# A change to a kernel

A Trainium2 kernel in Tile for eight cores. Each change is traced through the code before it is run; then its result is given, and at the end why.

## The inputs

From the reference program:

~~~python
D_MODEL = 1024
BATCH = 1
SEQ = 256
DEPTH = 2
GLA_HEADS = 4
GLA_KEY = D_MODEL // 2
GLA_VAL = D_MODEL
GLA_DK = GLA_KEY // GLA_HEADS
GLA_DV = GLA_VAL // GLA_HEADS
GLA_GATE_RANK = 16
GLA_TAU = 16.0
GLA_CHUNK = 64
GLA_SPLITS = (GLA_KEY, GLA_KEY, GLA_VAL, GLA_VAL, GLA_GATE_RANK)
GLA_COLS = 2 * GLA_KEY + 2 * GLA_VAL + GLA_GATE_RANK
RWKV_DIM = D_MODEL // 2
RWKV_HEAD = 64
RWKV_HEADS = RWKV_DIM // RWKV_HEAD
RWKV_DECAY_RANK = 64
RWKV_A_RANK = 64
RWKV_G_RANK = 128
RWKV_SPLITS = (RWKV_DIM, RWKV_DECAY_RANK, RWKV_DIM, RWKV_DIM, RWKV_A_RANK, RWKV_G_RANK)
RWKV_COLS = 3 * RWKV_DIM + RWKV_DECAY_RANK + RWKV_A_RANK + RWKV_G_RANK
RWKV_LN_EPS = 64e-5
N_IN = GLA_COLS + RWKV_COLS + 2 * D_MODEL
FFN_DIM = ((8 * D_MODEL // 3 + 255) // 256) * 256
N_EXPERTS = 8
MOE_TOP_K = 2
MOE_FFN = 7 * D_MODEL // 2
N_DENSE = (DEPTH + 1) // 2
N_MOE = DEPTH // 2
NORM_EPS = 1e-6
kernel_name = 'hybrid_gla_rwkv7_moe_adaln'
~~~

The reference program's inputs, by name, type and shape, before any split over the cores:

~~~text
x: bfloat16 [1, 256, 1024]
c: bfloat16 [1, 1024]
w_ada: bfloat16 [2, 1024, 6144]
b_ada: bfloat16 [2, 6144]
ln1_g: bfloat16 [2, 1024]
ln2_g: bfloat16 [2, 1024]
w_in: bfloat16 [2, 1024, 6928]
gla_alpha_up: bfloat16 [2, 16, 512]
gla_alpha_b: bfloat16 [2, 512]
gla_norm_g: bfloat16 [2, 1024]
gla_w_o: bfloat16 [2, 1024, 1024]
rwkv_mu: bfloat16 [2, 1792]
rwkv_w0: bfloat16 [2, 512]
rwkv_w2: bfloat16 [2, 64, 512]
rwkv_a0: bfloat16 [2, 512]
rwkv_a2: bfloat16 [2, 64, 512]
rwkv_g2: bfloat16 [2, 128, 512]
rwkv_k_k: bfloat16 [2, 512]
rwkv_k_a: bfloat16 [2, 512]
rwkv_r_k: bfloat16 [2, 8, 64]
rwkv_lnx_g: bfloat16 [2, 512]
rwkv_lnx_b: bfloat16 [2, 512]
rwkv_w_o: bfloat16 [2, 512, 1024]
w_out: bfloat16 [2, 1024, 1024]
ffn_w1: bfloat16 [1, 1024, 2816]
ffn_w3: bfloat16 [1, 1024, 2816]
ffn_w2: bfloat16 [1, 2816, 1024]
moe_router: bfloat16 [1, 1024, 8]
moe_w1: bfloat16 [1, 8, 1024, 3584]
moe_w3: bfloat16 [1, 8, 1024, 3584]
moe_w2: bfloat16 [1, 8, 3584, 1024]
lnf_g: bfloat16 [1024]
~~~

## The kernel

This version passes the check below. Parts that the changes do not touch are left out, as marked.

~~~python
import math
from concourse import mybir, bass
from concourse.masks import make_identity
from concourse.kernels.custom_comms import mesh
A = mybir.AluOpType
F = mybir.ActivationFunctionType
BF = mybir.dt.bfloat16
F32 = mybir.dt.float32
HF = mybir.dt.float16
X = mybir.AxisListType.X
# ... lines 11 to 17 stand in the diff
    for n in ("ln1_g", "ln2_g", "gla_norm_g", "rwkv_w0", "rwkv_a0", "rwkv_k_k", "rwkv_k_a", "rwkv_lnx_g", "rwkv_lnx_b"):
        s[n] = (None, ALL)
    for n in ("rwkv_w2", "rwkv_a2", "rwkv_g2", "gla_w_o", "rwkv_w_o", "w_out", "ffn_w1", "ffn_w3", "ffn_w2"):
        s[n] = (None, None, ALL)
    s["x"] = (None, None, ALL)
# ... lines 23 to 30 left out
def kernel(tc, ins, outs):
    nc = tc.nc
    V, S, P, D, Q = nc.vector, nc.scalar, nc.gpsimd, nc.sync, nc.tensor
# ... lines 34 to 38 left out
    cst = tc.sbuf_pool(name="cst", bufs=1)
    wts = tc.sbuf_pool(name="wts", bufs=1)
    act = tc.sbuf_pool(name="act", bufs=1)
    psp = tc.psum_pool(name="psp", bufs=1)
    with cst as cst, wts as wts, act as act, psp as psp:
        cnt = [0]
# ... lines 45 to 51 stand in the diff
        def at(shape, dt, name, bufs=1, cls=CLS):
            n = math.prod(shape[1:]) * (4 if dt == F32 else 2)
            cnt[0] += 1
            for lim, tag, b in cls:
                if n <= lim:
                    return (act if cls is CLS else mix[0]).tile(shape, dt, name=f"{name}_{cnt[0]}", tag=tag, bufs=b)
# ... lines 58 to 61 left out
        with tc.manual_schedule(engines={mybir.EngineType.Activation, mybir.EngineType.PE, mybir.EngineType.Pool}):
            ident = cst.tile([128, 128], BF, name="ident")
            make_identity(nc, ident[:])
# ... lines 65 to 69 left out
            V.tensor_copy(identf[:], ident[:])
            ones_b = cst.tile([128, 128], BF, name="ones_b")
            V.memset(ones_b[:], 1.0)
            zb = cst.tile([128, 128], BF, name="zb")
            V.memset(zb[:], 0.0)
# ... lines 75 to 79 left out
            V.tensor_tensor(out=cen[:], in0=ident[:64, :64], in1=c64[:], op=A.subtract)
# ... lines 81 to 85 left out
            eps6 = cst.tile([128, 1], F32, name="eps6")
            eps5 = cst.tile([128, 1], F32, name="eps5")
            epsl = cst.tile([128, 1], F32, name="epsl")
            iota = cst.tile([128, 256], F32, name="iota")
# ... lines 90 to 96 left out
            V.memset(eps6[:], 1e-6)
            V.memset(eps5[:], 1e-5)
            V.memset(epsl[:], 64e-5 / 4096.0)
            def late_consts():
                for m, op, cm, st in ((mstr, A.is_gt, -1, 1), (minc, A.is_ge, -1, 1), (mlow, A.is_gt, 1, -1)):
                    P.memset(m[:], 1.0)
                    P.affine_select(out=m[:], in_=m[:], pattern=[[0, 2], [st, 128]], compare_op=op, fill=0.0, base=0, channel_multiplier=cm)
# ... lines 104 to 108 left out
                P.iota(iota[:], [[1, 256]], base=0, channel_multiplier=0, allow_small_or_imprecise_dtypes=True)
# ... lines 110 to 115 left out
            def after(x, y, sync=True):
                c = mybir.DependencyClass.Sync if sync else mybir.DependencyClass.NoSync
                tc.add_manual_dep(x.ins, y.ins.name, mybir.DependencyInfo(c, mybir.DependencyReason.DATA), reason="order")
# ... lines 119 to 125 left out
            def vload(g, name, src, n, w=128, c0=0, new=True, eng=None):
# ... lines 127 to 130 left out
                (eng or P).dma_start(out=vrs[g][r:r + n, c0:c0 + w], in_=src)
            def bada(g, l, q, eng):
                vload(g, f"bada{l}", ins["b_ada"][l].rearrange("(s c) -> s c", s=6)[:, bass.ds(q * 128, 128)], 6, eng=eng)
            S.preload_act_table_set("exp_and_others")
# ... lines 135 to 140 left out
            for nm, parts in MU:
                c0 = 0
                for i, (o, dyn, w) in enumerate(parts):
                    sl = bass.ds(ppid * 64 + o, w) if dyn else slice(o, o + w)
                    vload(1, "mu" + nm, ins["rwkv_mu"][:, sl], 2, w, c0, i == 0)
                    c0 += w
            for nm in ("k_k", "w0", "a0"):
                vload(1, nm, ins["rwkv_" + nm][:, :], 2, 64)
            def late_q():
                def add(name, src, w):
# ... lines 151 to 153 left out
                    queue.append(lambda: (vrs[3][r:r + 2, 0:w], src))
                for nm in ("k_a", "lnx_g", "lnx_b"):
                    add(nm, ins["rwkv_" + nm][:, :], 64)
# ... lines 157 to 162 left out
            rtb = cst.tile([128, 8], BF, name="rtb")
            queue = []
            issued = []
            def pump(n, gate=None, depth=4):
                for _ in range(min(n, len(queue))):
                    dst, src = queue.pop(0)()
                    i = D.dma_start(out=dst, in_=src)
                    if issued:
                        after(i, issued[-1], False)
                    if gate is not None:
                        after(i, gate)
                        gate = None
                    if len(issued) >= depth and dst.free_size() > 128:
                        after(i, issued[-depth])
                    issued.append(i)
            wada = [None, None]
            ada_r = {}
            def ada_q(ss):
                def mk(s_):
                    def f():
                        if wada[0] is None:
                            wada[0] = wts.tile([128, 8, 2, 128], BF, name="wada0", tag="moe", bufs=NM)
# ... lines 185 to 187 left out
            def ada_block_q(l, i, base, n):
                def mk(h):
                    def f():
                        if (l, i) not in ada_r:
                            ada_r[l, i] = wts.tile([128, 8, 128 * n], BF, name=f"wadr{l}{i}", tag="moe", bufs=NM)
# ... lines 193 to 195 left out
            def small_q():
                queue.append(lambda: (vrs[2][0:6, :], ins["b_ada"][1].rearrange("(s c) -> s c", s=6)[:, bass.ds(spid * 128, 128)]))
                queue.append(lambda: (vrs[2][6:7, :], ins["lnf_g"][:].unsqueeze(0)))
                queue.append(lambda: (rtb[:], ins["moe_router"][0]))
            win = [None, None]
            WCOL = {"k": (64, 3088 + 576, 64, 64), "r": (0, 3088, 64, 64), "wd": (192, 3088 + 512, 0, 64), "v": (128, 3088 + 1088, 64, 64),
                    "ad": (384, 3088 + 1600, 0, 64), "gd": (256, 3088 + 1664, 0, 128), "pa": (448, 3072, 0, 16),
                    "q": (512, 0, -128, 128), "kg": (640, 512, -128, 128), "vg": (768, 1024, 128, 128), "pg": (896, 2048, 128, 128),
                    "ga": (1024, 4880, 128, 128), "gb": (1152, 5904, 128, 128)}
            WA = ("k", "r", "wd", "v", "ad", "pa", "gd")
            WB = ("ga", "gb", "pg", "vg", "kg", "q")
            def win_q(l, names):
                def mk(nm, h):
                    def f():
                        if win[l] is None:
                            win[l] = wts.tile([128, 8, 1280], BF, name=f"win{l}", tag="win")
                        d0, s0, mul, w = WCOL[nm]
# ... lines 213 to 216 left out
                for nm in names:
                    queue.extend([mk(nm, 0), mk(nm, 1)] if l == 1 and WCOL[nm][3] == 128 else [mk(nm, None)])
            lw = [{}, {}]
            LW = {"w2": ([64, 64], lambda l: ins["rwkv_w2"][l]), "a2": ([64, 64], lambda l: ins["rwkv_a2"][l]),
                  "g2": ([128, 64], lambda l: ins["rwkv_g2"][l]), "aup": ([16, 128], lambda l: ins["gla_alpha_up"][l]),
                  "wo": ([128, 8, 128], lambda l: ins["gla_w_o"][l].rearrange("(p k) c -> p k c", k=8)),
                  "rwo": ([128, 4, 128], lambda l: ins["rwkv_w_o"][l].rearrange("(p k) c -> p k c", k=4)),
                  "wout": ([128, 8, 128], lambda l: ins["w_out"][l].rearrange("(p k) c -> p k c", k=8))}
            def lw_q(l, names):
# ... lines 226 to 232 stand in the diff
            MT = [(0, 128), (128, 128), (256, 96)]
            fw = {}
            def ffn_q():
                def one(nm):
                    def f(h):
                        def g():
                            if nm not in fw:
                                fw[nm] = wts.tile([128, 8, 352], BF, name="f" + nm, tag="moe", bufs=NM)
                            return fw[nm][:, 4 * h:4 * h + 4, :], ins["ffn_" + nm][0].rearrange("(k p) c -> p k c", p=128)[:, 4 * h:4 * h + 4, :]
                        return g
                    return [f(0), f(1)]
                def two(j, m0, M):
                    def f():
                        if "w2" not in fw:
                            fw["w2"] = wts.tile([128, 3, 8, 128], BF, name="fw2", tag="moe", bufs=NM)
# ... lines 248 to 251 left out
            mox, nmox = [None], [0]
            MSUB = 4
            def moe_src(n, fc, i):
                k0, kn = i * 8 // MSUB, 8 // MSUB
                if n == "w2":
                    src = ins["moe_w2"][0, 0][fc * 512:(fc + 1) * 512, :].rearrange("(f p) c -> p f c", p=128)
                    return slice(k0 // 2, (k0 + kn) // 2), src[:, k0 // 2:(k0 + kn) // 2, :]
                return slice(k0, k0 + kn), ins["moe_" + n][0, 0].rearrange("(k p) c -> p k c", p=128)[:, k0:k0 + kn, fc * 512:(fc + 1) * 512]
# ... lines 260 to 267 stand in the diff
                    def f():
                        if (n, fc) not in mw:
                            if fc == 2 and n != "w1":
                                t = wts.tile([128, 2, 8, 512], BF, name="mwin", tag="win")
                                mw["w3", fc], mw["w2", fc] = t[:, 0, :, :], t[:, 1, :, :].rearrange("p k c -> p (k c)").rearrange("p (f c) -> p f c", f=4)
                            else:
                                mw[n, fc] = moe_tile(n, fc)[:]
                        sl, src = moe_src(n, fc, i)
                        return mw[n, fc][:, sl, :], src
                    return f
                for n in ("w1", "w3", "w2"):
                    queue.extend(mk(n, i) for i in range(MSUB))
# ... lines 280 to 284 left out
            FREE = len(queue)
# ... lines 286 to 288 left out
            lw_q(0, ("wo", "rwo", "wout"))
# ... lines 290 to 296 left out
            N1 = len(queue) - FREE - N0 - N0W
            ada_block_q(1, 1, 384, 3)
            win_q(1, WB)
            N2 = len(queue) - FREE - N0 - N0W - N1
            lw_q(1, ("wo", "rwo", "wout"))
            N4 = 3 + 2 * MSUB
            N3 = 7 * MSUB
            for fc in range(7):
                moe_q(fc)
            pump(FREE)
            tabs = {}
            def columns(g):
                n = nrow[g]
                pv = ps()
                Q.matmul(pv[:, 0:n], lhsT=vrs[g][:n, :], rhs=ident[:n, :n], start=True, stop=True)
# ... lines 312 to 326 left out
            for t in range(2):
                Q.matmul(pxt[:, t * 128:(t + 1) * 128], lhsT=xtok[:, t, :], rhs=ident[:], start=True, stop=True)
# ... lines 329 to 333 left out
            S.activation(out=cth[:], in_=tabs[0]["vec"][:, 0:8], func=F.Tanh, scale=0.5)
            cact = cst.tile([128, 8], HF, name="cact")
            V.scalar_tensor_tensor(out=cact[:], in0=cth[:], scalar=1.0, in1=tabs[0]["hlf"][:, 0:8], op0=A.add, op1=A.mult)
            mod = cst.tile([128, 2, 6], F32, name="mod")
            def adaln_first():
                for s_ in (1, 0):
# ... lines 340 to 342 left out
                    V.tensor_scalar(out=mod[:, 0, s_:s_ + 1], in0=pm[:, 0:1], scalar1=vc("bada0", s_), scalar2=None, op0=A.add)
            def adaln_rest(l):
# ... lines 345 to 353 left out
                allgather(moA[:], mo[:], "R p f -> S p R f")
                g, r = row[f"bada{l}"]
                mv = moA[:].rearrange("p r s -> p (r s)").rearrange("p (s b) -> p s b", b=8)[:, :, bass.ds(vpid, 1)].rearrange("p s o -> p (s o)")
                V.tensor_tensor(out=mod[:, l, s0:6], in0=mv, in1=tabs[g]["vec"][:, r + s0:r + 6], op=A.add)
            gp = cst.tile([128, 4], F32, name="gp")
            gh = cst.tile([128, 4], F32, name="gh")
            def gains(l, i):
                s_, nm = ((1, "ln1"), (4, "ln2"))[i]
                V.scalar_tensor_tensor(out=gp[:, 2 * l + i:2 * l + i + 1], in0=mod[:, l, s_:s_ + 1], scalar=1.0, in1=vc(nm, l), op0=A.add, op1=A.mult)
            def gate_half(l):
                V.tensor_scalar(out=gh[:, 2 * l:2 * l + 1], in0=mod[:, l, 2:3], scalar1=0.5, scalar2=None, op0=A.mult)
            LN_SET, EXP_SET = "natural_log_exp_and_others", "exp_and_others"
            def allgather(dst, src, pat, sizes=None, stream=None):
                mesh.tile_mesh_allgather_device(tc, dst, src, pat, sizes, replica_groups=G8, stream=stream)
            NW = 19
            def rstd(xT, nm, nw=NW):
                sq = at([128, 256], BF, "sq", 2)
                S.activation(out=sq[:], in_=xT[:], func=F.Square)
                S.preload_act_table_set(LN_SET)
                p1 = ps()
                Q.matmul(p1[0:1, 0:256], lhsT=ones_b[:, 0:1], rhs=sq[:], start=True, stop=True)
# ... lines 375 to 377 left out
                allgather(ss8[:], ss[:], "R p f -> S (R p) f")
                warm(6)
                p2 = ps()
                Q.matmul(p2[:, 0:256], lhsT=k8[:], rhs=ss8[:], start=True, stop=True)
                warm(nw)
                lg = at([128, 256], F32, "lnms", 2)
                S.activation(out=lg[:], in_=p2[:, 0:256], func=F.Ln, bias=eps6[:, 0:1])
                rs = at([128, 256], F32, "rs", 2)
                S.activation(out=rs[:], in_=lg[:], func=F.Exp, scale=-0.5)
# ... lines 387 to 390 left out
            def normed(l, which, nw=NW):
                i = 2 * l + which
                rs = rstd(xT_cur[0], f"{l}{which}", nw)
                xg = at([128, 256], F32, "xg", 2)
                P.tensor_scalar(out=xg[:], in0=xT_cur[0][:], scalar1=gp[:, i:i + 1], scalar2=None, op0=A.mult)
                xs = at([128, 256], F32, "xs", 2)
                V.tensor_tensor(out=xs[:], in0=xg[:], in1=rs[:], op=A.mult)
                hm = at([128, 256], HF, "hm", 2)
                sh = mod[:, l, 3 * which:3 * which + 1]
                V.tensor_scalar(out=hm[:], in0=xs[:], scalar1=sh, scalar2=None, op0=A.add)
                return xs, hm, sh
            xT_cur = [xT]
            wz = cst.tile([128, 256], BF, name="wz")
            V.memset(wz[:], 0.0)
            def warm(n):
                p = ps()
                for _ in range(n):
                    Q.matmul(p[:, 0:256], lhsT=ident[:], rhs=wz[:], start=True, stop=True)
            ts = lambda j: slice(j * 128, (j + 1) * 128)
            def halves(t):
                return t.rearrange("p (j t) -> p j t", j=2)
            def chunks(t):
                return t.rearrange("p (c t) -> p c t", t=64)
            def mixer(l):
                w, d = win[l], lw[l]
                _, hm, _ = normed(l, 0)
                h = hT[0]
                allgather(h[:, :, H0:H0 + 256], hm[:], "R p f -> S p R f")
                S.preload_act_table_set(EXP_SET)
# ... lines 420 to 432 left out
                def shift_tmp(p, nm, M):
                    t = mt([128, 256], F32, "shtmp")
                    S.activation(out=t[:M], in_=p[:M, 1:257], func=F.Identity, scale=vc("mu" + nm, l, M, "omv"))
                    return t
                def shifted(o, p, t, nm, a, b):
                    V.scalar_tensor_tensor(out=o, in0=p[a:b, 0:256], scalar=vc("mu" + nm, l, b, "vec", a), in1=t[a:b, :], op0=A.mult, op1=A.add)
                p_rk, first = proj(0, 128)
                pump(N0 if l == 0 else N3, first)
# ... lines 441 to 446 left out
                S.activation(out=sqk[:], in_=kT[:], func=F.Square, scale=vc("k_k", l, 64))
# ... lines 448 to 455 left out
                if l == 0:
                    columns(3)
                    for i in range(2):
                        V.tensor_scalar(out=rkb[i][:], in0=ones_b[:64, :64], scalar1=vc("r_k", i, 64), scalar2=None, op0=A.mult)
                p_ad, _ = proj(384, 80)
                t3 = shift_tmp(p_ad, "ad", 64)
                p_gab = ps("pg")
                gproj(p_gab, 0, 1024)
                warm(3)
                pss = ps()
                for j in range(2):
                    Q.matmul(pss[:, j:j + 1], lhsT=sqk[:, ts(j)], rhs=ones_b[:64, 0:1], start=True, stop=True)
# ... lines 468 to 475 left out
                S.activation(out=thw[:], in_=pz[:64, 0:256], func=F.Tanh, scale=0.5, bias=vc("w0", l, 64, "hlf"))
# ... lines 477 to 486 left out
                S.activation(out=tha[:], in_=pza[:64, 0:256], func=F.Tanh, scale=0.5, bias=vc("a0", l, 64, "hlf"))
                pab = gt([16, 256], HF, "pab")
                S.activation(out=pab[:], in_=p_ad[64:80, 1:257], func=F.Copy)
# ... lines 490 to 492 left out
                S.activation(out=Lam, in_=chunks(cl[:]), func=F.Exp, scale=-KAP)
                iLam = mt([64, 256], F32, "iLam")
                S.activation(out=iLam[:], in_=cl[:], func=F.Exp, scale=KAP)
                V.tensor_tensor(out=dgi[:], in0=identf[:].unsqueeze(1).to_broadcast([128, 2, 128]),
                                in1=inv[:].unsqueeze(2).to_broadcast([128, 2, 128]), op=A.mult)
# ... lines 498 to 521 left out
                pz2 = ps("pg")
                Q.matmul(pz2[:, 0:256], lhsT=d["aup"][:], rhs=pab[:], start=True, stop=True)
                azb = gt([128, 256], F32, "azb")
                S.activation(out=azb[:], in_=pz2[:, 0:256], func=F.Abs, bias=vc("alb", l))
                p_g = ps("pg")
# ... lines 527 to 533 left out
                V.tensor_tensor(out=Y[:], in0=halves(pA[:, 0:256]), in1=mstr[:], op=A.mult)
# ... lines 535 to 559 left out
                def g1():
                    V.scalar_tensor_tensor(out=sil[:], in0=thp[:], scalar=1.0, in1=p_g[:, 0:256], op0=A.add, op1=A.mult)
                    lz = gt([128, 256], F32, "lz")
                    S.activation(out=lz[:], in_=ez[:], func=F.Ln, bias=1.0)
# ... lines 564 to 568 left out
                def g2():
                    eb = gt([128, 256], F32, "eb")
                    S.activation(out=eb[:], in_=G["bc"][:], func=F.Exp, scale=1.0 / 16.0)
                    ieb = gt([128, 256], F32, "ieb")
                    S.activation(out=ieb[:], in_=G["bc"][:], func=F.Exp, scale=-1.0 / 16.0)
# ... lines 574 to 576 left out
                    ebl = chunks(eb[:])[:, :, 63:64].to_broadcast([128, 4, 64])
# ... lines 578 to 581 left out
                def g3():
                    pat = ps("pg")
# ... lines 584 to 586 left out
                    V.tensor_tensor(out=att[:], in0=halves(pat[:, 0:256]), in1=minc[:], op=A.mult)
                    pvk = ps("pg")
                    for j in range(2):
                        Q.matmul(pvk[:, ts(j)], lhsT=vgT[:, ts(j)], rhs=ident[:], start=True, stop=True)
                    for j in range(2):
                        Q.matmul(pvk[:, 256 + j * 128:384 + j * 128], lhsT=G["kd"][:, ts(j)], rhs=ident[:], start=True, stop=True)
                    vk = gt([128, 4, 128], HF, "vk")
                    S.activation(out=vk[:].rearrange("p a t -> p (a t)"), in_=pvk[:], func=F.Copy)
                    G.update(att=att, vk=vk)
                def g4(n):
                    vk = G["vk"]
                    if n == 0:
                        G["pkv"] = [ps("pg"), ps("pg")]
# ... lines 600 to 610 left out
                    S.activation(out=gb[:], in_=gn[:], func=F.Copy)
                    G[n + 1] = gb
                def g5():
                    sqo = gt([128, 256], BF, "sqo")
                    pO = ps("pg")
# ... lines 616 to 622 left out
                def g5b():
                    pO, sqo = G["pO"], G["sqo"]
                    S.activation(out=sqo[:], in_=pO[:, 0:256], func=F.Square)
                    po1 = ps("pg")
                    Q.matmul(po1[0:1, 0:256], lhsT=ones_b[:, 0:1], rhs=sqo[:], start=True, stop=True)
# ... lines 628 to 630 left out
                    allgather(sso8[:], sso[:], "R p f -> S (R p) f")
# ... lines 632 to 634 left out
                def g6():
                    warm(12)
                    po2 = ps("pg")
                    Q.matmul(po2[:, 0:256], lhsT=sel8[:], rhs=G["sso8"][:], start=True, stop=True)
                    lno = gt([128, 256], F32, "lno")
                    S.activation(out=lno[:], in_=po2[:, 0:256], func=F.Ln, bias=eps5[:, 0:1])
                    rso = gt([128, 256], F32, "rso")
                    S.activation(out=rso[:], in_=lno[:], func=F.Exp, scale=-0.5)
# ... lines 643 to 645 left out
                    allgather(uaA[:], ua[:], "R (q k) t -> S (R q) k t", {"q": 16})
                    G["uaA"] = uaA
                LamL = Lam[:, :, 63:64].to_broadcast([64, 4, 64])
# ... lines 649 to 652 left out
                E = {}
                def e1():
# ... lines 655 to 657 left out
                    S.activation(out=E["gT"][:], in_=pg_[:64, 0:256], func=F.Copy)
                    pbk = ps()
                    for j in range(2):
                        Q.matmul(pbk[:, j * 128:j * 128 + 64], lhsT=bbar[:, ts(j)], rhs=ident[:64, :64], start=True, stop=True)
                        Q.matmul(pbk[:, j * 128 + 64:j * 128 + 128], lhsT=kbar[:, ts(j)], rhs=ident[:64, :64], start=True, stop=True)
                    BK = mt([128, 2, 2, 64], HF, "BK")
                    S.activation(out=BK[:].rearrange("p j a t -> p (j a t)"), in_=pbk[:, 0:256], func=F.Copy)
                    E["BK"] = BK
                def e2():
# ... lines 667 to 671 left out
                    V.tensor_tensor(out=E["RbT"][:], in0=halves(pA2[:, 0:256]), in1=minc[:], op=A.mult)
                    E["RkT"] = mt([128, 2, 128], HF, "RkT")
                    V.tensor_tensor(out=E["RkT"][:], in0=halves(pA2[:, 256:512]), in1=minc[:], op=A.mult)
# ... lines 675 to 681 left out
                def e0():
                    V.tensor_tensor(out=AkT[:], in0=halves(pK[:, 0:256]), in1=mstr[:], op=A.mult)
                    pR = ps()
                    for j in range(2):
                        Q.matmul(pR[:, j * 128:j * 128 + 64], lhsT=AR[:, j, 0, :], rhs=ident[:64, :64], start=True, stop=True)
                        Q.matmul(pR[:, j * 128 + 64:j * 128 + 128], lhsT=AkT[:, j, :], rhs=Vc[:, j, :], start=True, stop=True)
                    R = mt([128, 256], HF, "R")
                    S.activation(out=R[:], in_=pR[:, 0:256], func=F.Copy)
                    E["R"] = R
                def e6():
                    S.activation(out=thg[:], in_=gdT[:], func=F.Tanh, scale=0.5)
                    S.activation(out=thp[:], in_=p_g[:, 0:256], func=F.Tanh, scale=0.5)
                    S.preload_act_table_set(LN_SET)
                    P.tensor_scalar(out=sg[:], in0=thg[:], scalar1=0.5, scalar2=0.5, op0=A.mult, op1=A.add)
                def e7():
                    S.activation(out=vgT[:], in_=p_g[:, 256:512], func=F.Copy)
                    if l == 0:
                        pump(N0W)
# ... lines 700 to 705 left out
                def square(i):
# ... lines 707 to 714 left out
                    S.activation(out=Yn[:].rearrange("p j t -> p (j t)"), in_=pq[:, 256:512], func=F.Copy)
# ... lines 716 to 719 left out
                def apply(i):
                    pr_ = ps()
                    for j in range(2):
                        Q.matmul(pr_[:, ts(j)], lhsT=YX[i][0][:, j, :], rhs=E["R"][:, ts(j)], start=True, stop=True)
                    Rn = mt([128, 256], HF, "R")
                    V.tensor_tensor(out=Rn[:], in0=pr_[:, 0:256], in1=E["R"][:], op=A.add)
                    E["R"] = Rn
                square(0)
                warm(2)
                p_kq = G["p_kq"] = ps("pg")
# ... lines 730 to 735 left out
                warm(3)
# ... lines 737 to 742 left out
                warm(3)
# ... lines 744 to 747 left out
                warm(3)
# ... lines 749 to 753 left out
                warm(3)
# ... lines 755 to 760 left out
                warm(3)
                g3()
                apply(5)
                R = E["R"]
                Rv = R[:].rearrange("p (j a t) -> p j a t", j=2, a=2)
# ... lines 766 to 780 left out
                S.activation(out=Sb[1][:], in_=pH[0][:64, 0:64], func=F.Copy)
                Gm = mt([64, 2, 64], HF, "Gm")
                Hs = mt([64, 2, 64], F32, "Hs")
                for n in (1, 2):
# ... lines 785 to 787 left out
                    S.activation(out=Hs[:, n - 1, :], in_=pH[n % 2][:64, o:o + 64], func=F.Copy)
# ... lines 789 to 792 left out
                V.tensor_tensor(out=Qm[:], in0=halves(pQ[:64, 0:256]), in1=AR[:, :, 1, :], op=A.add)
# ... lines 794 to 809 left out
                S.activation(out=sqy[:], in_=pY[:64, 0:256], func=F.Square)
# ... lines 811 to 813 left out
                S.activation(out=lnv[:], in_=pvr[:64, 0:256], func=F.Ln, bias=epsl[:64, 0:1])
                rsd = mt([64, 256], F32, "rsd")
                S.activation(out=rsd[:], in_=lnv[:], func=F.Exp, scale=-0.5)
                y1 = mt([64, 256], F32, "y1")
                V.scalar_tensor_tensor(out=y1[:], in0=pY[:64, 0:256], scalar=vc("lnx_g", l, 64), in1=rsd[:], op0=A.mult, op1=A.mult)
                y2 = mt([64, 256], F32, "y2")
                V.tensor_tensor(out=y2[:], in0=y1[:], in1=E["bl"][:], op=A.add)
                ub = mt([64, 256], HF, "ub")
                V.tensor_tensor(out=ub[:], in0=y2[:], in1=E["gT"][:], op=A.mult)
                ubA = at([128, 4, 256], HF, "ubA")
# ... lines 824 to 830 stand in the diff
                mb = mt([128, 256], F32, "mb")
                V.scalar_tensor_tensor(out=mb[:], in0=tgb[:], scalar=1.0, in1=pyb[:, 0:256], op0=A.add, op1=A.mult)
                warm(13)
                pya = ps()
                for k in range(8):
                    Q.matmul(pya[:, 0:256], lhsT=d["wo"][:, k, :], rhs=uaA[:, k, :], start=k == 0, stop=k == 7)
# ... lines 837 to 841 left out
                allgather(mgA[:], mg[:], "R (q k) t -> S (R q) k t", {"q": 16})
                warm(24)
                pxo = ps()
                for k in range(8):
                    Q.matmul(pxo[:, 0:256], lhsT=d["wout"][:, k, :], rhs=mgA[:, k, :], start=k == 0, stop=k == 7)
# ... lines 847 to 852 stand in the diff
                allgather(h[:, :, H0:H0 + 256], hm[:], "R p f -> S p R f")
                S.preload_act_table_set(EXP_SET)
                acs = []
                first = None
                for j, (m0, M) in enumerate(MT):
                    p1, p3 = ps(), ps()
                    for pp, nm in ((p1, "w1"), (p3, "w3")):
                        for k in range(8):
                            i = Q.matmul(pp[:M, 0:256], lhsT=fw[nm][:, k, m0:m0 + M], rhs=h[:, k, H0:H0 + 256], start=k == 0, stop=k == 7)
                            first = first or i
                    if j == 0:
                        pump(N2, None, 2)
                    th = at([128, 256], F32, "fth", 2)
                    S.activation(out=th[:M], in_=p1[:M, 0:256], func=F.Tanh, scale=0.5)
                    u = at([128, 256], F32, "fu", 2)
                    V.scalar_tensor_tensor(out=u[:M], in0=th[:M], scalar=1.0, in1=p1[:M, 0:256], op0=A.add, op1=A.mult)
                    a = at([128, 256], HF, "fa", 3)
                    V.scalar_tensor_tensor(out=a[:M], in0=p3[:M, 0:256], scalar=0.5, in1=u[:M], op0=A.mult, op1=A.mult)
                    aA = at([128, 8, 256], HF, f"faA{j}")
                    allgather(aA[:M], a[:M], "R p f -> S p R f", None, "b" if j == 1 else None)
# ... lines 873 to 881 stand in the diff
                for j, (m0, M) in enumerate(MT):
                    for k in range(8):
                        Q.matmul(p[:, 0:256], lhsT=fw["w2"][:M, j, k, :], rhs=acs[j][:M, k, :], start=j == 0 and k == 0, stop=j == 2 and k == 7)
                xn = at([128, 256], F32, "xT", 2)
                V.scalar_tensor_tensor(out=xn[:], in0=p[:, 0:256], scalar=mod[:, l, 5:6], in1=xT_cur[0][:], op0=A.mult, op1=A.add)
# ... lines 887 to 921 stand in the diff
                m1 = mx[:, :, 0:1].rearrange("p t o -> p (t o)")
                m2 = mx[:, :, 1:2].rearrange("p t o -> p (t o)")
                dd = at([128, 2, 2], F32, "dd")
                V.tensor_tensor(out=dd[:, 0, :], in0=m2, in1=m1, op=A.subtract)
                V.tensor_tensor(out=dd[:, 1, :], in0=le[:], in1=m1, op=A.subtract)
                sel = at([128, 2], F32, "sel")
                V.tensor_tensor(out=sel[:], in0=le[:], in1=m2, op=A.is_ge)
                selb = at([128, 2], BF, "selb")
                V.tensor_copy(selb[:], sel[:])
                pp0, pp1 = ps("pg"), ps("pg")
                Q.matmul(pp0[:, 0:1], lhsT=ustr[:], rhs=selb[:, 0:1], start=True, stop=True)
                Q.matmul(pp1[:, 0:1], lhsT=ones_b[:], rhs=selb[:, 0:1], start=True, stop=False)
                Q.matmul(pp1[:, 0:1], lhsT=ustr[:], rhs=selb[:, 1:2], start=False, stop=True)
                pos = at([128, 2], F32, "pos")
                V.tensor_copy(pos[:, 0:1], pp0[:, 0:1])
                V.tensor_copy(pos[:, 1:2], pp1[:, 0:1])
                pc = ps("pg")
                for t in range(2):
                    Q.matmul(pc[0:1, 0:1], lhsT=selb[:, t:t + 1], rhs=ones_b[:, 0:1], start=t == 0, stop=t == 1)
                cn = at([1, 1], mybir.dt.int32, "cn")
                V.tensor_scalar(out=cn[:], in0=pc[0:1, 0:1], scalar1=1.0, scalar2=float(W), op0=A.max, op1=A.min)
# ... lines 943 to 953 stand in the diff
                V.tensor_scalar(out=den[:], in0=ee[:, 0, :], scalar1=1.0, scalar2=None, op0=A.add)
                V.reciprocal(out=den[:], in_=den[:])
                cmb = at([128, 2], F32, "cmb")
                V.tensor_tensor(out=cmb[:], in0=ee[:, 1, :], in1=den[:], op=A.mult)
                V.tensor_tensor(out=cmb[:], in0=cmb[:], in1=sel[:], op=A.mult)
# ... lines 959 to 965 stand in the diff
                    for kk in range(2):
# ... lines 967 to 977 stand in the diff
                    for t in range(2):
                        Q.matmul(ppt[:, st * 256 + t * 128:st * 256 + (t + 1) * 128], lhsT=PW[:, t, st * 128:(st + 1) * 128], rhs=ident[:], start=True, stop=True)
                PT = at([128, 2, 256], BF, "PT")
# ... lines 981 to 994 stand in the diff
                    for hh in range(2):
                        p1, p3 = pb[2 * hh], pb[2 * hh + 1]
                        for pp, wt in ((p1, wt1), (p3, wt3)):
                            for f2 in range(2):
                                ft = 2 * hh + f2
                                for k in range(8):
                                    Q.matmul(pp[:, f2 * W:(f2 + 1) * W].shape_from_register(sreg), lhsT=wt[:, k, ft * 128:(ft + 1) * 128],
                                             rhs=heT[:, k, :].shape_from_register(sreg), start=k == 0, stop=k == 7)
                        th = at([128, 512], F32, "mth")
                        S.activation(out=th[:], in_=p1[:], func=F.Tanh, scale=0.5)
                        u = at([128, 512], F32, "mu_")
                        V.scalar_tensor_tensor(out=u[:], in0=th[:], scalar=1.0, in1=p1[:], op0=A.add, op1=A.mult)
                        ac = at([128, 2, W], BF, "mac")
                        V.scalar_tensor_tensor(out=ac[:].rearrange("p f s -> p (f s)"), in0=p3[:], scalar=0.5, in1=u[:], op0=A.mult, op1=A.mult)
                        acs.append(ac)
                    if prev is not None:
                        down(prev)
# ... lines 1012 to 1040 stand in the diff
                    else:
                        S.activation(out=dst, in_=po[:], func=F.Copy)
                got = at([128, 8, 256], HF, "got")
                mesh.tile_mesh_alltoall_device(tc, got[:], part[:], replica_groups=G8)
                px = ps()
                for r in range(8):
                    Q.matmul(px[:, 0:256], lhsT=ident[:], rhs=got[:, r, :], start=r == 0, stop=r == 7)
                xn = at([128, 256], F32, "xT", 2)
                V.scalar_tensor_tensor(out=xn[:], in0=px[:, 0:256], scalar=mod[:, l, 5:6], in1=xT_cur[0][:], op0=A.mult, op1=A.add)
                xT_cur[0] = xn
            mixpool = tc.sbuf_pool(name="mix", bufs=1)
# ... lines 1052 to 1058 left out
            moxpool = tc.sbuf_pool(name="mox", bufs=1)
            mox[0] = moxpool.__enter__()
            pump(10, None, 2)
            moe(1)
            moxpool.__exit__(None, None, None)
            xf = xT_cur[0]
            yf = at([128, 256], HF, "yf")
            V.tensor_scalar(out=yf[:], in0=xf[:], scalar1=vc("lnf", 0), scalar2=None, op0=A.mult)
# ... lines 1067 to 1097 stand in the diff
~~~

## The check

Each version is built for the chip and then run in the instruction-level simulator with its race detector on. The run must end, and the outputs must be finite and agree with the reference within bounds. A version can fail by a data race, a semaphore race, a deadlock, NaN or inf, wrong values, a read of memory that it has not written, or a refusal by the build. The simulator fills memory that was never written with NaN and refuses most reads of bytes that still belong to an earlier tile. Tile gives a tile its slot at its first write; tiles of one tag take their slots in the order in which the code first writes them, while other ready work may be reordered; a deadlock over slots is found when the kernel is built.

## Change 1, to the kernel above

~~~diff
--- before.py
+++ after.py
@@ -11,7 +11,7 @@
 G8 = [list(range(8))]
 ALL = ("core_a", "core_b", "hbm")
 KAP = 0.5 * math.exp(-0.5)
-NM = 8
+NM = 9
 H0 = 16
 def input_shard_spec():
     s = {}
@@ -45,7 +45,7 @@
         def ps(tag="ps"):
             cnt[0] += 1
             return psp.tile([128, 512], F32, name=f"ps{cnt[0]}", tag=tag, bufs=5 if tag == "ps" else 3)
-        CLS = ((64, "s64", 14), (256, "s256", 2), (512, "s512", 8), (1024, "s1k", 10), (2048, "s2k", 5), (4096, "s4k", 5))
+        CLS = ((64, "s64", 14), (256, "s256", 2), (512, "s512", 8), (1024, "s1k", 10), (2048, "s2k", 5), (4160, "s4k", 4))
         MCLS = ((64, "m64", 4), (256, "m256", 8), (512, "m512", 18), (1024, "m1k", 15), (1040, "mlam", 2))
         GCLS = ((256, "g256", 4), (512, "g512", 12), (1024, "g1k", 14))
         mix = [None]
@@ -226,7 +226,7 @@
                 def mk(nm):
                     def f():
                         shp, src = LW[nm]
-                        lw[l][nm] = wts.tile(shp, BF, name=f"{nm}{l}", tag=nm, bufs=2)
+                        lw[l][nm] = wts.tile(shp, BF, name=f"{nm}{l}", tag=nm, bufs=1 if nm in ("wo", "rwo", "wout") else 2)
                         return lw[l][nm][:], src(l)
                     return f
                 queue.extend(mk(nm) for nm in names)
@@ -260,8 +260,8 @@
             def moe_tile(n, fc):
                 shp = [128, 4, 1024] if n == "w2" else [128, 8, 512]
                 nmox[0] += 1
-                if NM < nmox[0] <= NM + 6:
-                    return mox[0].tile(shp, BF, name=f"m{n}{fc}", tag="mox", bufs=6)
+                if NM < nmox[0] <= NM + 5:
+                    return mox[0].tile(shp, BF, name=f"m{n}{fc}", tag="mox", bufs=5)
                 return wts.tile(shp, BF, name=f"m{n}{fc}", tag="moe", bufs=NM)
             def moe_q(fc):
                 def mk(n, i):
@@ -824,7 +824,7 @@
                 allgather(ubA[:], ub[:], "R (q k) t -> S (R q) k t", {"q": 16}, "b")
                 g6()
                 uaA = G["uaA"]
-                pump(N1 if l == 0 else MSUB, None, 2)
+                pump(N1 if l == 0 else 2 * MSUB, None, 2)
                 pyb = ps()
                 for k in range(4):
                     Q.matmul(pyb[:, 0:256], lhsT=d["rwo"][:, k, :], rhs=ubA[:, k, :], start=k == 0, stop=k == 3)
@@ -847,6 +847,10 @@
                 xn = at([128, 256], F32, "xT", 2)
                 V.scalar_tensor_tensor(out=xn[:], in0=pxo[:, 0:256], scalar=gh[:, 2 * l:2 * l + 1], in1=xT_cur[0][:], op0=A.mult, op1=A.add)
                 xT_cur[0] = xn
+            rtf = cst.tile([128, 8], F32, name="rtf")
+            shb = cst.tile([128, 128], F32, name="shb")
+            shA = cst.tile([128, 8], F32, name="shA")
+            shr = cst.tile([128, 8], F32, name="shr")
             def ffn(l):
                 _, hm, _ = normed(l, 1)
                 h = hT[1]
@@ -873,9 +877,15 @@
                     acs.append(aA)
                 columns(2)
                 adaln_rest(1)
+                V.tensor_copy(rtf[:], rtb[:])
+                V.tensor_scalar(out=shb[:], in0=mod[:, 1, 3:4].to_broadcast([128, 128]), scalar1=1.0, scalar2=None, op0=A.mult)
+                allgather(shA[:].unsqueeze(2), shb[:, 0:1], "R p f -> S p R f", None, "b")
                 gains(1, 0)
                 gains(1, 1)
                 gate_half(1)
+                psr = ps()
+                Q.matmul(psr[:, 0:8], lhsT=shb[:], rhs=rtf[:], start=True, stop=True)
+                V.tensor_copy(shr[:], psr[:, 0:8])
                 pump(N4, None, 2)
                 warm(8)
                 p = ps()
@@ -887,35 +897,47 @@
                 xT_cur[0] = xn
             W = 256
             def moe(l):
-                xs, hm, sh = normed(l, 1, 6)
-                S.preload_act_table_set(EXP_SET)
-                hf = at([128, 256], F32, "hf")
-                V.tensor_scalar(out=hf[:], in0=xs[:], scalar1=sh, scalar2=None, op0=A.add)
-                rtf = cst.tile([128, 8], F32, name="rtf")
-                V.tensor_copy(rtf[:], rtb[:])
+                i3 = 2 * l + 1
+                sq = at([128, 256], BF, "sq", 2)
+                S.activation(out=sq[:], in_=xT_cur[0][:], func=F.Square)
+                S.preload_act_table_set(LN_SET)
+                xg = at([128, 256], F32, "xg", 2)
+                V.tensor_scalar(out=xg[:], in0=xT_cur[0][:], scalar1=gp[:, i3:i3 + 1], scalar2=None, op0=A.mult)
+                hm = at([128, 256], HF, "hm", 2)
+                V.tensor_copy(hm[:], xg[:])
                 pl = ps()
                 for t in range(2):
-                    Q.matmul(pl[:, t * 8:(t + 1) * 8], lhsT=hf[:, t * 128:(t + 1) * 128], rhs=rtf[:], start=True, stop=True)
+                    Q.matmul(pl[:, 16 + t:17 + t], lhsT=sq[:, t * 128:(t + 1) * 128], rhs=ones_b[:, 0:1], start=True, stop=True)
+                for t in range(2):
+                    Q.matmul(pl[:, t * 8:(t + 1) * 8], lhsT=xg[:, t * 128:(t + 1) * 128], rhs=rtf[:], start=True, stop=True)
+                lgp = at([128, 26], F32, "lgp")
+                V.tensor_copy(lgp[:, 18:26], shr[:])
+                V.tensor_copy(lgp[:, 0:18], pl[:, 0:18])
+                lgA = at([128, 8, 26], F32, "lgA")
+                allgather(lgA[:], lgp[:], "R p f -> S p R f")
+                pt = ps()
+                for t in range(2):
+                    Q.matmul(pt[:, t * 128:(t + 1) * 128], lhsT=hm[:, t * 128:(t + 1) * 128], rhs=ident[:], start=True, stop=True)
+                hk = at([128, 2, 128], HF, "hk")
+                V.tensor_copy(hk[:].rearrange("p t d -> p (t d)"), pt[:, 0:256])
+                hkA = at([128, 8, 256], HF, "hkA")
+                allgather(hkA[:], hk[:].rearrange("p t d -> p (t d)"), "R p f -> S p R f", None, "b")
                 pb = [ps() for _ in range(4)]
                 def clear(b_):
                     S.activation(out=halves(b_[:]), in_=wz[:].unsqueeze(1).to_broadcast([128, 2, 256]), func=F.Copy)
                 clear(pb[0])
                 clear(pb[1])
-                lgp = at([128, 16], F32, "lgp")
-                V.tensor_copy(lgp[:], pl[:, 0:16])
-                lgA = at([128, 8, 16], F32, "lgA")
-                allgather(lgA[:], lgp[:], "R p f -> S p R f")
-                pt = ps()
-                for t in range(2):
-                    Q.matmul(pt[:, t * 128:(t + 1) * 128], lhsT=hm[:, t * 128:(t + 1) * 128], rhs=ident[:], start=True, stop=True)
-                hk = at([128, 2, 128], HF, "hk")
-                S.activation(out=hk[:].rearrange("p t d -> p (t d)"), in_=pt[:, 0:256], func=F.Copy)
-                hkA = at([128, 8, 256], HF, "hkA")
-                allgather(hkA[:], hk[:].rearrange("p t d -> p (t d)"), "R p f -> S p R f", None, "b")
+                warm(8)
+                lgr = at([128, 26], F32, "lgr")
+                V.tensor_reduce(out=lgr[:], in_=lgA[:].rearrange("p r e -> p e r"), axis=X, op=A.add)
+                lnm = at([128, 2], F32, "lnm")
+                S.activation(out=lnm[:], in_=lgr[:, 16:18], func=F.Ln, scale=1.0 / 1024.0, bias=eps6[:, 0:1])
+                rst = at([128, 2], F32, "rst")
+                S.activation(out=rst[:], in_=lnm[:], func=F.Exp, scale=-0.5)
                 lg = at([128, 16], F32, "lg")
-                V.tensor_reduce(out=lg[:], in_=lgA[:].rearrange("p r e -> p e r"), axis=X, op=A.add)
                 mx = at([128, 2, 8], F32, "mx")
                 for t in range(2):
+                    V.scalar_tensor_tensor(out=lg[:, t * 8:(t + 1) * 8], in0=lgr[:, t * 8:(t + 1) * 8], scalar=rst[:, t:t + 1], in1=lgr[:, 18:26], op0=A.mult, op1=A.add)
                     V.max(out=mx[:, t, :], in_=lg[:, t * 8:(t + 1) * 8])
                 le = at([128, 2], F32, "le")
                 V.tensor_copy(le[:], lg[:].rearrange("p (t e) -> p t e", t=2)[:, :, bass.ds(vpid, 1)].rearrange("p t o -> p (t o)"))
@@ -943,11 +965,14 @@
                 nreg = nc.values_load(cn[0:1, 0:1], engines=[mybir.EngineType.PE], min_val=1, max_val=W)
                 sreg = Q.shape_register(0)
                 Q.move_shape([sreg], [[(1, nreg)]])
-                Pm = at([128, 2, 256], BF, "Pm")
+                selr = at([128, 2], F32, "selr")
+                V.tensor_tensor(out=selr[:], in0=sel[:], in1=rst[:], op=A.mult)
+                Pm = at([128, 2, 256], HF, "Pm")
                 for t in range(2):
-                    V.tensor_scalar(out=Pm[:, t, :], in0=iota[:], scalar1=pos[:, t:t + 1], scalar2=sel[:, t:t + 1], op0=A.is_equal, op1=A.mult)
+                    V.tensor_scalar(out=Pm[:, t, :], in0=iota[:], scalar1=pos[:, t:t + 1], scalar2=selr[:, t:t + 1], op0=A.is_equal, op1=A.mult)
                 ee = at([128, 2, 2], F32, "ee")
                 S.activation(out=ee[:], in_=dd[:], func=F.Exp)
+                S.preload_act_table_set(EXP_SET)
                 clear(pb[2])
                 clear(pb[3])
                 den = at([128, 2], F32, "den")
@@ -959,7 +984,6 @@
                 PW = at([128, 2, 256], BF, "PW")
                 for t in range(2):
                     V.tensor_scalar(out=PW[:, t, :], in0=iota[:], scalar1=pos[:, t:t + 1], scalar2=cmb[:, t:t + 1], op0=A.is_equal, op1=A.mult)
-                part = at([128, 8, 256], HF, "part")
                 heT = at([128, 8, W], BF, "heT")
                 for q4 in range(4):
                     pg = ps("pg")
@@ -967,11 +991,12 @@
                         k = q4 * 2 + kk
                         for t in range(2):
                             i = Q.matmul(pg[:, kk * W:(kk + 1) * W], lhsT=hkA[:, k, t * 128:(t + 1) * 128], rhs=Pm[:, t, :], start=t == 0, stop=t == 1)
-                    dst = heT[:, q4 * 2:q4 * 2 + 2, :].rearrange("p k s -> p (k s)")
-                    if q4 % 2 == 0:
-                        S.activation(out=dst, in_=pg[:], func=F.Copy)
-                    else:
-                        V.tensor_copy(dst, pg[:])
+                    for kk in range(2):
+                        k = q4 * 2 + kk
+                        if kk == 0:
+                            S.activation(out=heT[:, k, :], in_=pg[:, kk * W:(kk + 1) * W], func=F.Identity, bias=shA[:, k:k + 1])
+                        else:
+                            V.tensor_scalar(out=heT[:, k, :], in0=pg[:, kk * W:(kk + 1) * W], scalar1=shA[:, k:k + 1], scalar2=None, op0=A.add)
                 pump(len(queue), i)
                 ppt = ps("pg")
                 for st in range(2):
@@ -981,14 +1006,14 @@
                 V.tensor_copy(PT[:], halves(ppt[:]))
                 py = [ps("pg"), ps("pg"), ps("pg"), ps()]
                 for b_ in py:
-                    Q.matmul(b_[:], lhsT=zb[:], rhs=zb[:, 0:1].to_broadcast([128, 512]), start=True, stop=False)
+                    clear(b_)
                 prev = None
                 def down(prev):
                     fc, acs, wt2 = prev
-                    for ft in range(4):
-                        for m in range(8):
-                            Q.matmul(py[m // 2][:, (m % 2) * W:(m % 2) * W + W].shape_from_register(sreg), lhsT=wt2[:, ft, m * 128:(m + 1) * 128],
-                                     rhs=acs[ft // 2][:, ft % 2, :].shape_from_register(sreg), start=False, stop=fc == 6 and ft == 3 and m % 2 == 1)
+                    order = [(ft, m) for ft in range(4) for m in range(8)] if fc < 6 else [(ft, m) for m in range(8) for ft in range(4)]
+                    for ft, m in order:
+                        Q.matmul(py[m // 2][:, (m % 2) * W:(m % 2) * W + W].shape_from_register(sreg), lhsT=wt2[:, ft, m * 128:(m + 1) * 128],
+                                 rhs=acs[ft // 2][:, ft % 2, :].shape_from_register(sreg), start=fc == 0 and ft == 0 and m % 2 == 0, stop=fc == 6 and ft == 3 and m % 2 == 1)
                 for fc in range(7):
                     wt1, wt3, wt2 = mw["w1", fc], mw["w3", fc], mw["w2", fc]
                     acs = []
@@ -1012,29 +1037,30 @@
                     prev = (fc, acs, wt2)
                 down(prev)
                 yT = at([128, 8, W], HF, "yT")
+                ysb = at([128, 2, 1024], HF, "ysb")
+                part = at([128, 8, 256], HF, "part")
                 for q4 in range(4):
                     dst = yT[:, 2 * q4:2 * q4 + 2, :].rearrange("p m s -> p (m s)")
                     if q4 % 2 == 0:
                         S.activation(out=dst, in_=py[q4][:], func=F.Copy)
                     else:
                         V.tensor_copy(dst, py[q4][:])
-                ysb = [at([128, 1024], HF, f"ysb{st}") for st in range(2)]
-                for hh in range(2):
+                for q4 in range(4):
+                    ptr = ps()
                     for st in range(2):
-                        ptr = ps()
-                        for m4 in range(4):
-                            Q.matmul(ptr[:, m4 * 128:(m4 + 1) * 128], lhsT=yT[:, 4 * hh + m4, st * 128:(st + 1) * 128], rhs=ident[:], start=True, stop=True)
-                        dst = ysb[st][:, hh * 512:(hh + 1) * 512]
-                        if st == 0:
-                            S.activation(out=dst, in_=ptr[:], func=F.Copy)
-                        else:
-                            V.tensor_copy(dst, ptr[:])
+                        for mm in range(2):
+                            Q.matmul(ptr[:, st * 256 + mm * 128:st * 256 + (mm + 1) * 128], lhsT=yT[:, 2 * q4 + mm, st * 128:(st + 1) * 128], rhs=ident[:], start=True, stop=True)
+                    dst, src = ysb[:, :, q4 * 256:(q4 + 1) * 256], halves(ptr[:])
+                    if q4 % 2 == 0:
+                        S.activation(out=dst, in_=src, func=F.Copy)
+                    else:
+                        V.tensor_copy(dst, src)
                 for q2 in range(4):
                     po = ps("pg")
                     for mm in range(2):
                         m = 2 * q2 + mm
                         for st in range(2):
-                            Q.matmul(po[:, mm * 256:(mm + 1) * 256], lhsT=ysb[st][:, m * 128:(m + 1) * 128], rhs=PT[:, st, :], start=st == 0, stop=st == 1)
+                            Q.matmul(po[:, mm * 256:(mm + 1) * 256], lhsT=ysb[:, st, m * 128:(m + 1) * 128], rhs=PT[:, st, :], start=st == 0, stop=st == 1)
                     dst = part[:, 2 * q2:2 * q2 + 2, :].rearrange("p m s -> p (m s)")
                     if q2 % 2 == 0:
                         V.tensor_copy(dst, po[:])
@@ -1067,31 +1093,29 @@
             sqf = at([128, 256], BF, "sqf")
             S.activation(out=sqf[:], in_=xf[:], func=F.Square)
             S.preload_act_table_set(LN_SET)
-            pf = ps()
+            pf, psf = ps(), ps()
             for t in range(2):
                 Q.matmul(pf[:, t * 128:(t + 1) * 128], lhsT=yf[:, t * 128:(t + 1) * 128], rhs=ident[:], start=True, stop=True)
-            yk = at([128, 256], HF, "yk")
-            V.tensor_copy(yk[:], pf[:, 0:256])
-            ykA = at([128, 2, 8, 128], HF, "ykA")
-            allgather(ykA[:], halves(yk[:]), "R p t d -> S p t R d")
-            psf = ps()
             for t in range(2):
                 Q.matmul(psf[:, t:t + 1], lhsT=sqf[:, t * 128:(t + 1) * 128], rhs=ones_b[:, 0:1], start=True, stop=True)
-            sf = at([128, 2], F32, "sf")
-            V.tensor_copy(sf[:], psf[:, 0:2])
-            sfA = at([128, 8, 2], F32, "sfA")
-            allgather(sfA[:], sf[:], "R p f -> S p R f", None, "b")
+            yk = at([128, 130], F32, "yk")
+            V.tensor_copy(yk[:, 0:128].bitcast(HF), pf[:, 0:256])
+            V.tensor_copy(yk[:, 128:130], psf[:, 0:2])
+            ykA = at([128, 8, 130], F32, "ykA")
+            allgather(ykA[:], yk[:], "R p f -> S p R f")
             sfs = at([128, 2], F32, "sfs")
-            V.tensor_reduce(out=sfs[:], in_=sfA[:].rearrange("p r t -> p t r"), axis=X, op=A.add)
+            V.tensor_reduce(out=sfs[:], in_=ykA[:, :, 128:130].rearrange("p r t -> p t r"), axis=X, op=A.add)
             lnf_ = at([128, 2], F32, "lnf")
             S.activation(out=lnf_[:], in_=sfs[:], func=F.Ln, scale=1.0 / 1024.0, bias=eps6[:, 0:1])
             rf = at([128, 2], F32, "rf")
             S.activation(out=rf[:], in_=lnf_[:], func=F.Exp, scale=-0.5)
             for t in range(2):
                 ob = at([128, 1024], BF, "ob")
-                src = ykA[:, t, :, :].rearrange("p r d -> p (r d)")
+                src = ykA[:, :, t * 64:(t + 1) * 64].bitcast(HF)
+                dst = ob[:].rearrange("p (r d) -> p r d", r=8)
                 if t == 0:
-                    V.tensor_scalar(out=ob[:], in0=src, scalar1=rf[:, t:t + 1], scalar2=None, op0=A.mult)
+                    V.tensor_scalar(out=dst, in0=src, scalar1=rf[:, t:t + 1], scalar2=None, op0=A.mult)
                 else:
-                    S.activation(out=ob[:], in_=src, func=F.Copy, scale=rf[:, t:t + 1])
+                    S.activation(out=dst[:, 0:4, :], in_=src[:, 0:4, :], func=F.Copy, scale=rf[:, t:t + 1])
+                    V.tensor_scalar(out=dst[:, 4:8, :], in0=src[:, 4:8, :], scalar1=rf[:, t:t + 1], scalar2=None, op0=A.mult)
                 (D if t == 0 else S).dma_start(out=out[0, t * 128:(t + 1) * 128, :], in_=ob[:])
~~~

### Trace

**Step 1. The hunks.**
- `NM` goes 8 to 9: tag "moe" slots.
- `CLS`: last class goes from 4096 bytes × 5 to 4160 × 4 (tag "s4k").
- `lw_q`: "wo", "rwo", "wout" drop to one slot each.
- `moe_tile`: "mox" drops from 6 slots to 5.
- `mixer`: second-layer pump goes from 4 pieces to 8.
- `cst` tile `rtf` moves out of `moe`, and `shb`, `shA`, `shr` are new; `ffn` fills them with a cast, a broadcast, an allgather on stream "b" and a matmul.
- `moe` head: the normalising allgather goes; `lgp`/`lgA` widen to 26 columns; new `lgr`, `lnm`, `rst`.
- `Pm` becomes fp16 and carries `rst`; `heT` adds `shA`, split over ScalarE and VectorE.
- `py`: zero matmuls become `clear`; `down` gets a start flag and another order for `fc == 6`.
- `ysb` becomes one tile, `part` is declared later.
- Tail: two gathers become one of [128, 130] F32 with bitcasts.

**Step 2. Space.** Per partition: "moe" +8192. "s4k": 5·4096 = 20480 to 4·4160 = 16640, −3840. "wo", "rwo", "wout" lose 2048 + 1024 + 2048 = 5120. `cst` gains 512 + 32 + 32 = 576 (`rtf` existed). Tag "s256", used now by `lgp` and `lgr` (104 bytes, padded to 128), adds 2·128 = 256. Sum: +64 while the mix pool is open. In the moe phase "mox" loses another 8192. 4160 is a multiple of 32. The phase with the mix pool open grows by only 64 bytes, and the moe phase does not grow.

**Step 3. Does a tile go to "mox" before that pool opens?** Moe pieces: 7·12 = 84. `N4 = 3 + 2 * MSUB` takes the three `lw` loads and 8 pieces (w1, w3 of fc 0: tiles 1, 2). `N3` takes 28: w2 of fc 0 (3), fc 1 (4–6), w1 of fc 2 (7), and fc 2's w3, w2 into "win", uncounted. The changed pump takes 8: w1 of fc 3 (8), w3 of fc 3 (9). `if NM < nmox[0] <= NM + 5` is false for 9, so it goes to `wts`. Then `mox[0] = moxpool.__enter__()`, and `pump(10, None, 2)` makes 10, 11 and 12 there. The last 30 pieces finish 12, make 13 and 14 (five "mox" tiles in all), then 15–19 return to "moe" and wait for tiles 1–5, read at fc 0 and fc 1. Those readers need none of the late tiles. The numbering agrees.

**Step 4. Single-slot `wo`, `rwo`, `wout`.** The layer 1 loads are first issued by `pump(N4, None, 2)` in `ffn(0)`. Their previous readers are matmuls of `mixer(0)`, earlier in PE order and dependent on none of those loads. No cycle.

**Step 5. "s4k" with four slots.** In `ffn`: `mgA`, then three `faA`: four. In `moe`, by first write: `hkA`, `heT`, `yT`, `ysb`, `part`, `got`, then `ykA`. `part` takes `hkA`'s slot, whose readers are the gather matmuls; `got` takes `heT`'s, last read by w1/w3 matmuls of fc 6; `ykA` takes `yT`'s, read by the `ptr` matmuls. Declaring `part` early or late makes no difference; its first write is after `ysb`'s. Every needed release comes before the write that waits for it.

**Step 6. Small tags.** `lgp` and `lgr` are 104 bytes, so they move to "s256" with two slots; `lgp` ends with its gather. "s64" in `moe`: lnm, rst, lg, mx, le, dd, sel, selb, pos, cn, selr, ee, den, cmb: 14 for 14 slots. "s1k" at peak: xT, PT and four `mac`, 6 of 10. `yk` is 520 bytes, also "s1k".

**Step 7. Who writes `rtb`, `mod` and `shA` before the moved reads?** `columns(2)` needs `vrs[2]`, and `rtb` is queued in the same `small_q`. The printed queue after `N1` holds only ada, win, lw and moe loads, so `small_q` lies in an earlier segment, already pumped. `mod[:, 1, 3:4]` is written by `adaln_rest(1)`, just above `shb` (`s0` for layer 1 is in left-out lines, but `mixer(1)` uses `mod[:, 1, 0]` and nothing else printed fills it). `shA` has shape [128, 8, 1] after `unsqueeze(2)` for `p R f`, all eight columns from eight ranks. `psr` gives each token row the sum of shift times router; both operands are F32.

**Step 8. Is the deferred normalisation the same function?** `pl` columns 0–15 hold partial logits of `x·gp`, 16–17 partial squares; the matmuls write all 18 columns copied. Each `start=True` clears bits only, per the Trainium skill's PSUM page, so earlier columns keep their data. After the sum over ranks, `lg = lgr * rst + lgr[:, 18:26]`, which is the router applied to normed plus shift. For the experts, `Pm` holds `sel * rst` at the token's position, and `hkA` holds unscaled fp16 values, giving the normed row; `shA[:, k:k + 1]` adds the shift for feature k·128 + p, matching rank k of `hkA`. Unused slots now hold the shift rather than 0, but `sreg` bounds the moving columns and their rows of `PT` are zero. Values agree up to fp16 rounding.

**Step 9. Two engines on one bank.** ScalarE reads `pg[:, 0:256]` while VectorE could read `pg[:, 256:512]`. The Trainium skill's PSUM page says even two reads of one bank and quadrant collide. Tile orders any same-bank pair of two engines within a tensor, so the pair is serial. `bias=shA` and `scalar1=shA` are legal [128, 1] F32 operands.

**Step 10. `py` without the zero matmul.** Trip fc 0: ft 0, m 0 has `start=True`, which clears the bank's bits and writes n columns from 0; m 1 finds clear bits from 256 and overwrites; ft 1 accumulates on both. Middle fc 3: no start, accumulate. fc 6: m outer, ft inner, same sums; stop at ft 3 of odd m. Columns past n keep the zeros from `clear`, and `yT` reads them as written zeros. The seed of 0 is also safe by the PSUM page's rule on seeded accumulation.

**Step 11. PSUM slots.** "ps" first writes: pl, pt, pb0, pb1, the `warm(8)` tile, then pb2 (pl's slot, after `lgp`), pb3 (pt's, after `hk`), py3 (the warm tile's). Exactly five are held in the loop. "pg": py0–2 follow pg2, pg3 and `ppt`, each drained by ScalarE or VectorE copies placed before. ScalarE's `clear` calls wait on nothing later in its own order. `ptr` and `po` follow drained banks.

**Step 12. `ysb` and the tail.** `ptr` column st·256 + mm·128 goes to `ysb[:, st, q4·256 + mm·128]`, i.e. m = 2·q4 + mm, as `po` reads it. In `yk`, 256 fp16 values fill 128 F32 words, and words 128–129 hold the squares; `ykA` is 8·130·4 = 4160 bytes, exactly the class limit. `ykA[:, :, t*64:(t+1)*64].bitcast(HF)` gives [128, 8, 128] with a contiguous last dim, matching `dst`. The gather moves words unchanged with one dtype. `ob`'s halves from ScalarE and VectorE are disjoint, and the store depends on both.

**Step 13. Tables and added waits.** Ln and Exp run under `LN_SET`, which holds both; `EXP_SET` follows `ee`. The new PE wait for `shb` in `ffn` hangs on the `moA` gather, which needs no later PE work.

**Step 14. Weighing.** No fault was followed to an end. The riskiest new access is the accumulation into `py`, closed by `start=fc == 0 and ft == 0 and m % 2 == 0` after `clear(b_)`; next is tile 9's placement, closed by `NM < nmox[0]`. Remaining doubt lies in the unseen mesh helper with a 4-byte row and in bitcast of a strided view. The forecast is a pass.

Verdict before the run: it passes the check (chance of passing: 85 in 100).

### Result

The version passed the check.

## Why change 1 passed

A near version produced NaN or inf:

~~~text
concourse.bass_interp.WorkerFailure: Worker process crashed during simulation: 1 (exit code 1), 2 (exit code 1), 3 (exit code 1), 4 (exit code 1), 6 (exit code 1), 7 (exit code 1), 8 (exit code 1)
Worker 1 raised bass_rust.NonfiniteError: yk_510_3043 has 8 nan elements, 0.02403846153846154%
(The other workers' errors are in this exception's `raised`, and on stderr.)
~~~

From that version to this one:

~~~diff
--- before.py
+++ after.py
@@ -1099,11 +1099,11 @@
             for t in range(2):
                 Q.matmul(psf[:, t:t + 1], lhsT=sqf[:, t * 128:(t + 1) * 128], rhs=ones_b[:, 0:1], start=True, stop=True)
-            yk = at([128, 260], HF, "yk")
-            V.tensor_copy(yk[:, 0:256], pf[:, 0:256])
-            V.tensor_copy(yk[:, 256:260].bitcast(F32), psf[:, 0:2])
-            ykA = at([128, 8, 260], HF, "ykA")
+            yk = at([128, 130], F32, "yk")
+            V.tensor_copy(yk[:, 0:128].bitcast(HF), pf[:, 0:256])
+            V.tensor_copy(yk[:, 128:130], psf[:, 0:2])
+            ykA = at([128, 8, 130], F32, "ykA")
             allgather(ykA[:], yk[:], "R p f -> S p R f")
             sfs = at([128, 2], F32, "sfs")
-            V.tensor_reduce(out=sfs[:], in_=ykA[:, :, 256:260].bitcast(F32).rearrange("p r t -> p t r"), axis=X, op=A.add)
+            V.tensor_reduce(out=sfs[:], in_=ykA[:, :, 128:130].rearrange("p r t -> p t r"), axis=X, op=A.add)
             lnf_ = at([128, 2], F32, "lnf")
             S.activation(out=lnf_[:], in_=sfs[:], func=F.Ln, scale=1.0 / 1024.0, bias=eps6[:, 0:1])
@@ -1112,5 +1112,5 @@
             for t in range(2):
                 ob = at([128, 1024], BF, "ob")
-                src = ykA[:, :, t * 128:(t + 1) * 128]
+                src = ykA[:, :, t * 64:(t + 1) * 64].bitcast(HF)
                 dst = ob[:].rearrange("p (r d) -> p r d", r=8)
                 if t == 0:
~~~

The riskiest place is the merged tail tile, where fp16 data and F32 sums of squares share `yk`. The message's count shows that the simulator judged `yk` as fp16, the dtype it was declared with and in which the gather reads it.

The near version declared `yk = at([128, 260], HF, "yk")` and wrote the sums through `yk[:, 256:260].bitcast(F32)`. Its message reports 8 nan elements, 0.02403846%: 8 of 128·260 = 33280, so the check counted fp16 elements. The carriers are the low halves of the 128·2 = 256 sums: the repaired version computes the same fp16 data and the same sums and passes with finite outputs, and an upper half would read as NaN only for a sum of about 2^121 or more. Those bits are arbitrary mantissa bits, and a half whose five exponent bits are all ones reads as fp16 NaN, or as inf if its other ten bits are zero (about 1 in 32, so about 8). The arithmetic was finite.

The passing version reverses the declaration: `yk = at([128, 130], F32, "yk")`, with the sums stored natively and the fp16 pairs written through `yk[:, 0:128].bitcast(HF)`. A packed word is a nonfinite F32 only if its eight exponent bits are all ones, which needs the upper fp16 to have exponent 31, itself inf or NaN. Finite fp16 data therefore cannot trip the check.

This follows from the two number formats; the check goes by the dtype of the view through which the gather reads the tile (here the declared dtype, as that read takes no bitcast), and the message's element count agrees. On a chip the near version's bits would likely travel unharmed (not run).

The trace in hindsight. The forecast was right. Step 12 came closest: it counted the words and the 4160 bytes and said "The gather moves words unchanged with one dtype". It never asked how packed bits look to the nonfinite check in the dtype of the view through which the gather reads them, so the pass was reached without the reason that matters most in the near version. Steps 8 and 10 closed the algebra and the PSUM start flag soundly. Step 7's "`small_q` lies in an earlier segment" rested on left-out lines, and step 5 took `mgA`'s slot class from left-out lines. The result settles step 14's two doubts, the 4-byte gather row and the strided bitcast, for the simulator only.

To carry over. When two dtypes are packed into one tile, check the dtype of the view through which each instruction or DMA reads it (the declared dtype only where the read takes no bitcast): finite fp16 pairs viewed as F32 stay finite, while the halves of finite F32 values viewed as fp16 can read as NaN and fail the simulator.
